# Feed-forward tail: schedule of the first down-projection weight splits on the Scalar and Vector engines around the last up-projection pair

A Trainium2 kernel in raw Bass, reviewed for correctness before it was run.

## The reference

~~~python
import jax, jax.numpy as jnp
from jax import lax
import numpy as np
D_MODEL = 2048
BATCH = 1
SEQ = 512
DEPTH = 1
GRID_W = 64
CTX_LEN = 256
MLA_HEADS = 6
MLA_NOPE = 128
MLA_ROPE = 64
MLA_V = 128
MLA_Q_LORA = 512
MLA_KV_LORA = 256
ML_HEADS = 4
ML_DH = 192
ML_CHUNK = 64
ML_CONV = 3
NA_HEADS = 4
NA_DH = 128
NA_KR = 8
NA_KC = 16
D_FF = 256 * ((8 * D_MODEL // 3 + 255) // 256)
FFN_CONV = 3
ROPE_BASE = 10000.0
EPS = 1e-6
Q_BLOCK = 128
N_MOD = 6
MLA_W = MLA_HEADS * MLA_V
ML_W = ML_HEADS * ML_DH
NA_W = NA_HEADS * NA_DH
D_MIX = MLA_W + ML_W + NA_W
IN_SIZES = (MLA_Q_LORA, MLA_KV_LORA, MLA_ROPE, ML_W, ML_W, ML_W, ML_W, 2 * ML_HEADS, 2 * ML_HEADS, NA_W, NA_W, NA_W)
D_IN = sum(IN_SIZES)
IN_OFFSETS = tuple(sum(IN_SIZES[:i + 1]) for i in range(len(IN_SIZES) - 1))
kernel_name = 'hybrid_mla_mlstm_natten_convffn_dit'
def rmsnorm(x, g):
    xf = x.astype(jnp.float32)
    y = xf * lax.rsqrt(jnp.mean(xf * xf, axis=-1, keepdims=True) + EPS)
    return (y * g.astype(jnp.float32)).astype(x.dtype)
def dwconv(x, w, b):
    k = w.shape[0]
    pad = k // 2
    y = lax.conv_general_dilated(x, w[:, None, :].astype(x.dtype), (1,), [(pad, pad)],
                                 dimension_numbers=('NWC', 'WIO', 'NWC'), feature_group_count=x.shape[-1])
    return y + b
def axial_rope(n_tokens, dim):
    t = jnp.arange(n_tokens)
    row = (t // GRID_W).astype(jnp.float32)
    col = (t % GRID_W).astype(jnp.float32)
    n_freq = dim // 4
    inv = ROPE_BASE ** (-jnp.arange(n_freq, dtype=jnp.float32) / n_freq)
    ang = jnp.concatenate([row[:, None] * inv, col[:, None] * inv], axis=-1)
    return jnp.cos(ang), jnp.sin(ang)
def apply_rope(x, cos, sin):
    xp = x.astype(jnp.float32).reshape(x.shape[:-1] + (x.shape[-1] // 2, 2))
    x1, x2 = xp[..., 0], xp[..., 1]
    y = jnp.stack([x1 * cos - x2 * sin, x1 * sin + x2 * cos], axis=-1)
    return y.reshape(x.shape).astype(x.dtype)
def ada_mod(cond, w, b):
    return jnp.split(jax.nn.silu(cond) @ w + b, N_MOD, axis=-1)
def block_attention(q, k, v, scale):
    B, S, H, dq = q.shape
    dv = v.shape[-1]
    nb = S // Q_BLOCK
    qb = jnp.moveaxis(q.reshape(B, nb, Q_BLOCK, H, dq), 1, 0)
    def attend(qi):
        s = jnp.einsum('bqhd,bkhd->bhqk', qi, k).astype(jnp.float32) * scale
        p = jax.nn.softmax(s, axis=-1).astype(v.dtype)
        return jnp.einsum('bhqk,bkhd->bqhd', p, v)
    o = lax.map(attend, qb)
    return jnp.moveaxis(o, 0, 1).reshape(B, S, H * dv)
def mla_qkv(q_lat_in, kv_lat_in, k_rope_in, q_norm, kv_norm, w_uq, w_uk, w_uv, rope):
    B, S, _ = q_lat_in.shape
    q = (rmsnorm(q_lat_in, q_norm) @ w_uq).reshape(B, S, MLA_HEADS, MLA_NOPE + MLA_ROPE)
    c_kv = rmsnorm(kv_lat_in, kv_norm)
    k_nope = (c_kv @ w_uk).reshape(B, S, MLA_HEADS, MLA_NOPE)
    v = (c_kv @ w_uv).reshape(B, S, MLA_HEADS, MLA_V)
    q_nope, q_rope = q[..., :MLA_NOPE], q[..., MLA_NOPE:]
    k_rope = k_rope_in
    if rope is not None:
        cos, sin = rope
        q_rope = apply_rope(q_rope, cos[:, None, :], sin[:, None, :])
        k_rope = apply_rope(k_rope, cos, sin)
    k_rope = jnp.broadcast_to(k_rope[:, :, None, :], (B, S, MLA_HEADS, MLA_ROPE))
    return (jnp.concatenate([q_nope, q_rope], axis=-1), jnp.concatenate([k_nope, k_rope], axis=-1), v)
def mlstm_prepare(q_in, k_in, v_in, o_in, i_in, f_in, conv_w, conv_b, i_bias, f_bias):
    B, S, _ = q_in.shape
    qk = jax.nn.silu(dwconv(jnp.concatenate([q_in, k_in], axis=-1), conv_w, conv_b))
    def heads(a):
        return a.reshape(B, S, ML_HEADS, ML_DH).transpose(0, 2, 1, 3).astype(jnp.float32)
    def gates(a, bias):
        return (a.reshape(B, S, 2, ML_HEADS) + bias).astype(jnp.float32).transpose(2, 0, 3, 1)
    q = heads(qk[..., :ML_W])
    k = heads(qk[..., ML_W:]) * (ML_DH ** -0.5)
    v = heads(v_in)
    log_i = gates(i_in, i_bias)
    log_f = jax.nn.log_sigmoid(gates(f_in, f_bias))
    o = jax.nn.sigmoid(o_in)
    return q, k, v, log_i, log_f, o
def mlstm_scan(q, k, v, log_i, log_f, state):
    B, H, S, d = q.shape
    L = ML_CHUNK
    nc = S // L
    def chunks(a):
        return jnp.moveaxis(a.reshape((B, H, nc, L) + a.shape[3:]), 2, 0)
    lower = jnp.tril(jnp.ones((L, L), dtype=bool))
    def step(carry, inp):
        C, n, m = carry
        qc, kc, vc, li, lf = inp
        b = jnp.cumsum(lf, axis=-1)
        dmat = jnp.where(lower, b[..., :, None] - b[..., None, :] + li[..., None, :], -jnp.inf)
        g = b + m[..., None]
        m_t = jnp.maximum(g, dmat.max(axis=-1))
        w_loc = jnp.exp(dmat - m_t[..., None])
        w_st = jnp.exp(g - m_t)
        a = jnp.einsum('bhtd,bhsd->bhts', qc, kc) * w_loc
        num = w_st[..., None] * jnp.einsum('bhvd,bhtd->bhtv', C, qc) + jnp.einsum('bhts,bhsv->bhtv', a, vc)
        den = w_st * jnp.einsum('bhd,bhtd->bht', n, qc) + a.sum(axis=-1)
        h = num / jnp.maximum(jnp.abs(den), jnp.exp(-m_t))[..., None]
        b_end = b[..., -1]
        e_log = b_end[..., None] - b + li
        m_new = jnp.maximum(b_end + m, e_log.max(axis=-1))
        decay = jnp.exp(b_end + m - m_new)
        e = jnp.exp(e_log - m_new[..., None])
        C_new = decay[..., None, None] * C + jnp.einsum('bhs,bhsv,bhsd->bhvd', e, vc, kc)
        n_new = decay[..., None] * n + jnp.einsum('bhs,bhsd->bhd', e, kc)
        return (C_new, n_new, m_new), h
    state, h = lax.scan(step, state, (chunks(q), chunks(k), chunks(v), chunks(log_i), chunks(log_f)))
    return state, jnp.moveaxis(h, 0, 2).reshape(B, H, S, d)
def mlstm_bidirectional(ctx_in, lat_in):
    qc, kc, vc, lic, lfc, oc = ctx_in
    ql, kl, vl, lil, lfl, ol = lat_in
    B, H, _, d = ql.shape
    h_ctx = jnp.zeros_like(qc)
    h_lat = jnp.zeros_like(ql)
    for direction in range(2):
        if direction == 1:
            flip = lambda a: jnp.flip(a, axis=2)
        else:
            flip = lambda a: a
        init = (jnp.zeros((B, H, d, d), jnp.float32), jnp.zeros((B, H, d), jnp.float32), jnp.zeros((B, H), jnp.float32))
        st_ctx, hc = mlstm_scan(flip(qc), flip(kc), flip(vc), flip(lic[direction]), flip(lfc[direction]), init)
        _, hl = mlstm_scan(flip(ql), flip(kl), flip(vl), flip(lil[direction]), flip(lfl[direction]), st_ctx)
        h_ctx = h_ctx + flip(hc)
        h_lat = h_lat + flip(hl)
    def merge(h, o):
        return (h.transpose(0, 2, 1, 3).reshape(o.shape) * o).astype(o.dtype)
    return merge(h_ctx, oc), merge(h_lat, ol)
def neighbourhood_attention(q, k, v, k_ctx, v_ctx, rpb):
    B, S, H, d = q.shape
    rows = S // GRID_W
    kr = min(NA_KR, rows)
    kc = NA_KC
    scale = d ** -0.5
    qg = q.reshape(B, rows, GRID_W, H, d)
    kg = k.reshape(B, rows, GRID_W, H, d)
    vg = v.reshape(B, rows, GRID_W, H, d)
    cols = jnp.arange(GRID_W)
    col_idx = jnp.clip(cols - kc // 2, 0, GRID_W - kc)[:, None] + jnp.arange(kc)[None, :]
    dc = col_idx - cols[:, None] + (NA_KC - 1)
    n_loc = kr * kc
    def one_row(r):
        r0 = jnp.clip(r - kr // 2, 0, rows - kr)
        kn = lax.dynamic_slice_in_dim(kg, r0, kr, axis=1)[:, :, col_idx]
        vn = lax.dynamic_slice_in_dim(vg, r0, kr, axis=1)[:, :, col_idx]
        qr = lax.dynamic_index_in_dim(qg, r, axis=1, keepdims=False)
        dr = r0 + jnp.arange(kr) - r + (NA_KR - 1)
        bias = rpb[:, dr[None, :, None], dc[:, None, :]].astype(jnp.float32)
        s_loc = jnp.einsum('bqhd,brqchd->bhqrc', qr, kn).astype(jnp.float32) * scale + bias
        s_ctx = jnp.einsum('bqhd,bkhd->bhqk', qr, k_ctx).astype(jnp.float32) * scale
        s = jnp.concatenate([s_loc.reshape(B, H, GRID_W, n_loc), s_ctx], axis=-1)
        p = jax.nn.softmax(s, axis=-1).astype(v.dtype)
        p_loc = p[..., :n_loc].reshape(B, H, GRID_W, kr, kc)
        return (jnp.einsum('bhqrc,brqchd->bqhd', p_loc, vn)
                + jnp.einsum('bhqk,bkhd->bqhd', p[..., n_loc:], v_ctx))
    o = lax.map(one_row, jnp.arange(rows))
    return jnp.moveaxis(o, 0, 1).reshape(B, S, H * d)
def token_mixers(hn_ctx, hn_lat, w_in, mla_q_norm, mla_kv_norm, mla_w_uq, mla_w_uk, mla_w_uv,
                 ml_conv_w, ml_conv_b, ml_i_bias, ml_f_bias, na_rpb, w_out, rope, need_ctx_out):
    pc = jnp.split(hn_ctx @ w_in, IN_OFFSETS, axis=-1)
    pl = jnp.split(hn_lat @ w_in, IN_OFFSETS, axis=-1)
    mq_c, mk_c, mv_c = mla_qkv(pc[0], pc[1], pc[2], mla_q_norm, mla_kv_norm, mla_w_uq, mla_w_uk, mla_w_uv, None)
    mq_l, mk_l, mv_l = mla_qkv(pl[0], pl[1], pl[2], mla_q_norm, mla_kv_norm, mla_w_uq, mla_w_uk, mla_w_uv, rope)
    mla_scale = (MLA_NOPE + MLA_ROPE) ** -0.5
    mla_lat = block_attention(mq_l, jnp.concatenate([mk_c, mk_l], axis=1), jnp.concatenate([mv_c, mv_l], axis=1), mla_scale)
    ml_ctx, ml_lat = mlstm_bidirectional(
        mlstm_prepare(pc[3], pc[4], pc[5], pc[6], pc[7], pc[8], ml_conv_w, ml_conv_b, ml_i_bias, ml_f_bias),
        mlstm_prepare(pl[3], pl[4], pl[5], pl[6], pl[7], pl[8], ml_conv_w, ml_conv_b, ml_i_bias, ml_f_bias))
    def na_heads(a):
        return a.reshape(a.shape[0], a.shape[1], NA_HEADS, NA_DH)
    nq_c, nk_c, nv_c = na_heads(pc[9]), na_heads(pc[10]), na_heads(pc[11])
    na_lat = neighbourhood_attention(na_heads(pl[9]), na_heads(pl[10]), na_heads(pl[11]), nk_c, nv_c, na_rpb)
    out_lat = jnp.concatenate([mla_lat, ml_lat, na_lat], axis=-1) @ w_out
    if not need_ctx_out:
        return None, out_lat
    mla_ctx = block_attention(mq_c, mk_c, mv_c, mla_scale)
    na_ctx = block_attention(nq_c, nk_c, nv_c, NA_DH ** -0.5)
    out_ctx = jnp.concatenate([mla_ctx, ml_ctx, na_ctx], axis=-1) @ w_out
    return out_ctx, out_lat
def conv_ffn(hn, w_up, conv_w, conv_b, w_down):
    u = dwconv(hn @ w_up, conv_w, conv_b)
    gate, val = jnp.split(u, 2, axis=-1)
    return (jax.nn.silu(gate) * val) @ w_down
def setup_inputs(seed: int = 0) -> dict:
    key = jax.random.key(seed)
    ks = jax.random.split(key, 25)
    f32 = jnp.float32
    L = DEPTH
    def nrm(i, shape, scale):
        return jax.random.normal(ks[i], shape, f32) * scale
    return {
        'x': nrm(0, (BATCH, SEQ, D_MODEL), 1.0),
        'c': nrm(1, (BATCH, D_MODEL), 1.0),
        'ctx': nrm(2, (BATCH, CTX_LEN, D_MODEL), 1.0),
        'c_ctx': nrm(3, (D_MODEL,), 1.0),
        'ada_w': nrm(4, (L, D_MODEL, N_MOD * D_MODEL), 0.5 * D_MODEL ** -0.5),
        'ada_b': nrm(5, (L, N_MOD * D_MODEL), 0.02),
        'norm1_g': 1.0 + nrm(6, (L, D_MODEL), 0.02),
        'norm2_g': 1.0 + nrm(7, (L, D_MODEL), 0.02),
        'w_in': nrm(8, (L, D_MODEL, D_IN), D_MODEL ** -0.5),
        'mla_q_norm': 1.0 + nrm(9, (L, MLA_Q_LORA), 0.02),
        'mla_kv_norm': 1.0 + nrm(10, (L, MLA_KV_LORA), 0.02),
        'mla_w_uq': nrm(11, (L, MLA_Q_LORA, MLA_HEADS * (MLA_NOPE + MLA_ROPE)), MLA_Q_LORA ** -0.5),
        'mla_w_uk': nrm(12, (L, MLA_KV_LORA, MLA_HEADS * MLA_NOPE), MLA_KV_LORA ** -0.5),
        'mla_w_uv': nrm(13, (L, MLA_KV_LORA, MLA_HEADS * MLA_V), MLA_KV_LORA ** -0.5),
        'ml_conv_w': nrm(14, (L, ML_CONV, 2 * ML_W), ML_CONV ** -0.5),
        'ml_conv_b': nrm(15, (L, 2 * ML_W), 0.02),
        'ml_i_bias': nrm(16, (L, 2, ML_HEADS), 0.1),
        'ml_f_bias': jnp.linspace(3.0, 6.0, ML_HEADS, dtype=f32) + nrm(17, (L, 2, ML_HEADS), 0.1),
        'na_rpb': nrm(18, (L, NA_HEADS, 2 * NA_KR - 1, 2 * NA_KC - 1), 0.1),
        'w_out': nrm(19, (L, D_MIX, D_MODEL), D_MIX ** -0.5),
        'ffn_w_up': nrm(20, (L, D_MODEL, 2 * D_FF), D_MODEL ** -0.5),
        'ffn_conv_w': nrm(21, (L, FFN_CONV, 2 * D_FF), FFN_CONV ** -0.5),
        'ffn_conv_b': nrm(22, (L, 2 * D_FF), 0.02),
        'ffn_w_down': nrm(23, (L, D_FF, D_MODEL), D_FF ** -0.5),
        'final_norm_g': 1.0 + nrm(24, (D_MODEL,), 0.02),
    }
def reference(x, c, ctx, c_ctx, ada_w, ada_b, norm1_g, norm2_g, w_in, mla_q_norm, mla_kv_norm,
              mla_w_uq, mla_w_uk, mla_w_uv, ml_conv_w, ml_conv_b, ml_i_bias, ml_f_bias, na_rpb, w_out,
              ffn_w_up, ffn_conv_w, ffn_conv_b, ffn_w_down, final_norm_g):
    rope = axial_rope(x.shape[1], MLA_ROPE)
    h = x
    hc = ctx
    for l in range(DEPTH):
        last = l == DEPTH - 1
        sh1, sc1, g1, sh2, sc2, g2 = ada_mod(c[:, None, :], ada_w[l], ada_b[l])
        sh1c, sc1c, g1c, sh2c, sc2c, g2c = ada_mod(c_ctx[None, :], ada_w[l], ada_b[l])
        hn_lat = rmsnorm(h, norm1_g[l]) * (1.0 + sc1) + sh1
        hn_ctx = rmsnorm(hc, norm1_g[l]) * (1.0 + sc1c) + sh1c
        mix_ctx, mix_lat = token_mixers(hn_ctx, hn_lat, w_in[l], mla_q_norm[l], mla_kv_norm[l], mla_w_uq[l],
                                        mla_w_uk[l], mla_w_uv[l], ml_conv_w[l], ml_conv_b[l], ml_i_bias[l],
                                        ml_f_bias[l], na_rpb[l], w_out[l], rope, not last)
        h = h + g1 * mix_lat
        h = h + g2 * conv_ffn(rmsnorm(h, norm2_g[l]) * (1.0 + sc2) + sh2,
                              ffn_w_up[l], ffn_conv_w[l], ffn_conv_b[l], ffn_w_down[l])
        if not last:
            hc = hc + g1c * mix_ctx
            hc = hc + g2c * conv_ffn(rmsnorm(hc, norm2_g[l]) * (1.0 + sc2c) + sh2c,
                                     ffn_w_up[l], ffn_conv_w[l], ffn_conv_b[l], ffn_w_down[l])
    return rmsnorm(h, final_norm_g)
_drawn_inputs = setup_inputs
def setup_inputs(seed=0):
    import zlib
    import numpy as np
    out = dict(_drawn_inputs(seed))
    spreads = {}
    factors = {'ctx': 3.367,
     'ada_b': 2.983,
     'norm1_g': 8.0,
     'norm2_g': 8.0,
     'mla_q_norm': 8.0,
     'mla_kv_norm': 8.0,
     'mla_w_uq': 3.843,
     'mla_w_uk': 4.146,
     'ml_conv_w': 2.955,
     'ml_conv_b': 64.0,
     'ml_i_bias': 28.896,
     'na_rpb': 8.0,
     'ffn_conv_b': 8.0,
     'final_norm_g': 8.212}
    for name, (base, spread) in spreads.items():
        noise = np.random.default_rng([zlib.crc32(name.encode()), seed]).standard_normal(out[name].shape)
        drawn = base * np.exp(spread * noise) if base else spread * noise
        out[name] = __import__('jax').numpy.asarray(drawn.astype(out[name].dtype))
    for name, factor in factors.items():
        out[name] = (out[name] * factor).astype(out[name].dtype)
    return out
~~~

## The kernel before

This version passed the check below.

Parts that the change does not touch are left out, as marked.

~~~python
from contextlib import ExitStack
import concourse.bass as bass
from concourse import mybir
F32 = mybir.dt.float32
F32R = mybir.dt.float32r
ACT = mybir.ActivationFunctionType
ALU = mybir.AluOpType
AX_X = mybir.AxisListType.X
P = 128
DM, SEQ, CTX = 2048, 512, 256
TOK = SEQ + CTX
KT = DM // P
GRID_W = 64
ROWS = SEQ // GRID_W
MLA_H, NOPE, ROPE, MLA_V, Q_LORA, KV_LORA = 6, 128, 64, 128, 512, 256
ML_H, ML_D = 4, 192
ML_W = ML_H * ML_D
HALF = ML_D // 2
NA_H, NA_D, NA_KR, NA_KC = 4, 128, 8, 16
NA_W = NA_H * NA_D
DFF = 256 * ((8 * DM // 3 + 255) // 256)
FT = DFF // P
GROUPS = 4
GT = FT // GROUPS
MLA_SCALE = float(NOPE + ROPE) ** -0.5
NA_SCALE = float(NA_D) ** -0.5
ML_SCALE = float(ML_D) ** -0.5
EPS = 1e-6
NEG = -1e30
QT = SEQ // P
KEYT = TOK // P
RPB_W = 128
RPB_C0 = GRID_W - 1 - (NA_KC - 1)
NA_QC, NA_WC = GRID_W // QT, 2 * NA_KC
NA_LOC = ROWS * NA_WC
NA_KEYS = NA_LOC + CTX
NA_FROM = (0, 8, 24, 32)
NA_KIND = (0, 1, 1, 2)
NA_EXT = NA_WC + 16
NA_ROWS = 2 * ROWS * (NA_H - 1) + ROWS
OFF = [0]
for _n in (Q_LORA, KV_LORA, ROPE, ML_W, ML_W, ML_W, ML_W, 2 * ML_H, 2 * ML_H, NA_W, NA_W, NA_W):
    OFF.append(OFF[-1] + _n)
O_QL, O_KV, O_KR, O_MQ, O_MK, O_MV, O_MO, O_I, O_F, O_NQ, O_NK, O_NV = OFF[:-1]
def _tiles(at, width):
    return [at + P * n for n in range(width // P)]
BOTH = _tiles(O_KV, KV_LORA) + [None] + _tiles(O_NK, NA_W) + _tiles(O_MK, ML_W) + _tiles(O_MV, ML_W) + _tiles(O_NV, NA_W)
LAT = _tiles(O_QL, Q_LORA) + _tiles(O_MQ, ML_W) + _tiles(O_MO, ML_W) + _tiles(O_NQ, NA_W)
IN_TILES = BOTH + LAT
NB, NI = len(BOTH), len(IN_TILES)
NFB = 4
FIRST = BOTH[:NFB] + LAT[:1]
LATER = BOTH[NFB:] + LAT[1:]
CONV = _tiles(O_MQ, ML_W) + _tiles(O_MK, ML_W)
VALS = _tiles(O_MV, ML_W) + _tiles(O_NV, NA_W)
V_COLS = P * len(VALS)
# ... lines 57 to 64 left out
KINDS = [kind_of(col) for col in LATER]
CONVS = [u for u, kind in enumerate(KINDS) if kind == "conv"]
VU = [u for u, kind in enumerate(KINDS) if kind == "value"]
def row_of(col):
    return P * IN_TILES.index(col)
R_KR = P * IN_TILES.index(None)
R_GATE = R_KR + ROPE
def positive(v):
    return not (isinstance(v, int) and v <= 0)
class Arena:
    def __init__(self, nc, base, size):
# ... lines 76 to 82 left out
GROUND = 210688
RING_F = 98304
T_W0 = 48768
T_X = 142976
QG_AT = 139264
SUMS_AT = 137216
def build_program(nc, A, out):
    outer = ExitStack()
    with outer:
        def sb(name, shape, dt=F32, ctx=outer):
            return ctx.enter_context(nc.sbuf_tensor(name, shape, dt))
        def ps(name, shape, ctx):
            return ctx.enter_context(nc.psum_tensor(name, shape, F32))
        def sem(name):
            return outer.enter_context(nc.semaphore(name))
        proj = nc.dram_tensor("proj", [NI * P, TOK], F32, kind="Internal").ap()
        mix = nc.dram_tensor("mix", [DM, SEQ], F32, kind="Internal").ap()
        vtok = nc.dram_tensor("vtok", [TOK, V_COLS], F32, kind="Internal").ap()
# ... lines 101 to 126 left out
        def front_sem(name):
            spent.append(front.enter_context(nc.semaphore(name)))
# ... lines 129 to 132 left out
def stage_front(nc, A, sb, ps, sem, pool_sem, proj, vtok, ones, eps, mod, bias_ada, g1col, g2col, gfcol, sc_ffn, lat):
    HB = KT // 2
    RING = 6
    NF = NFB + 1
    ORDER = (0, 2, 1, 3, 4)
    PIECES = (0, 2, 4, 6, 8, 10, 12, 14, 15, 16)
    ends = []
    with ExitStack() as ctx:
# ... lines 141 to 163 left out
        SPANS = ((0, SEQ), (SEQ, TOK))
# ... lines 165 to 217 left out
        REST = NI - NF
        PAIRS = REST // 2
        MID = (NB - NFB) // 2
        slot_free, done, last = [], [0, 0], [None, None]
        for e in range(NI):
            slot_free.append(last[e % 2])
            if e - NF in VU:
                last[e % 2] = (tv_ok, VU.index(e - NF) + 1)
            else:
                done[e % 2] += 1
                last[e % 2] = (stored[e % 2], 16 * done[e % 2])
        ends += [(v_st, 16 * len(VU))] + [(stored[s], 16 * done[s]) for s in range(2)]
        with nc.Block() as block:
# ... lines 231 to 236 left out
            def _(sp):
# ... lines 238 to 251 left out
                load(sp, 1, 1)
                with sp.Fori(1, PAIRS) as i:
                    load(sp, 2 * i, 0)
                    load(sp, 2 * i + 1, 1)
# ... lines 256 to 266 left out
            def _(pool):
# ... lines 268 to 292 left out
                with pool.Fori(1, KT) as k:
                    ada_rows(k)
            def split_hi(act, u, s, i):
                act.wait_ge(w_ld[s], 16 * (i + 1))
                if positive(u - 1):
# ... lines 298 to 370 left out
            def _(act):
# ... lines 372 to 409 left out
                for j in range(2, KT):
                    row_copy(j)
                    first_w_hi(j)
                    for n in range(2):
                        hn_high(j, n)
                split_hi(act, 0, 0, 0)
                act.wait_ge(tr, KT)
                for e, n in enumerate(ORDER):
# ... lines 418 to 424 left out
                act.wait_ge(pro_mm, KT)
                split_hi(act, 1, 1, 0)
                for u in range(REST):
                    if u == REST - 1:
# ... lines 429 to 438 left out
                    if u + 2 < REST:
                        split_hi(act, u + 2, u % 2, (u + 2) // 2)
                    if width_of(u) == TOK:
                        take(act, u)
                    give(act, u)
                    if u in (2 * KT + 1, 2 * KT + 2):
                        ada_copy(u - 2 * KT - 1)
            def split_lo(dve, u, s):
                dve.wait_ge(hi_ok, u + 1)
                if positive(u - 1):
# ... lines 449 to 451 left out
            def ada_step(dve, k, g):
# ... lines 453 to 456 left out
                col = cs[:, bass.ds(k, 1), 0:1].rearrange("p a b -> p (a b)")
                if isinstance(k, int) and k == 0:
                    nc.vector.tensor_scalar(acc[g], ada[g % 2], col, None, ALU.mult).then_inc(ada_ok, 1)
                else:
                    nc.vector.scalar_tensor_tensor(acc[g], ada[g % 2], col, acc[g], ALU.mult, ALU.add).then_inc(ada_ok, 1)
            @block.vector
            def _(dve):
# ... lines 464 to 489 left out
                for j in range(KT):
# ... lines 491 to 512 left out
                    for n in range(2):
                        hn_low(j, n)
                split_lo(dve, 0, 0)
                dve.wait_ge(pro_mm, KT)
                taps = 0
# ... lines 518 to 522 left out
                def outer_taps(u):
# ... lines 524 to 529 left out
                    for w in (0, 2):
                        for n, (a, b) in enumerate(spans):
# ... lines 532 to 539 left out
                            if n == 0 and w == 2 and len(spans) == 2 or w == 0 and n == len(spans) - 1:
                                dve.wait_ge(tap_ok, taps)
                for i in range(PAIRS):
                    split_lo(dve, 2 * i + 1, 1)
                    if i < KT:
                        ada_step(dve, i, 0)
                        ada_step(dve, i, 1)
                    context(2 * i)
                    outer_taps(2 * i)
                    if i < PAIRS - 1:
                        split_lo(dve, 2 * i + 2, 0)
                    if i < KT:
                        ada_step(dve, i, 2)
# ... lines 553 to 573 left out
            def product(pe, i, s, both):
                u = 2 * i + s
                pe.wait_ge(lo_ok, u + 1)
                if isinstance(u, int) and u < 2:
                    pe.wait_ge(ev_ok, 2 * (u + 1))
                else:
                    pe.wait_ge(ps_ok[s], i)
                trio = ((w_hi, hn_hi), (w_hi, hn_lo), (w_lo, hn_hi))
                if not both:
                    for k in range(KT):
                        for n, (w, x) in enumerate(trio):
# ... lines 585 to 720 left out
SM_AT = 58368
ML_AT = 99840
RING_AT = ML_AT + 81920
WORK_AT = 47360
ARENA = 203776
NSM_AT = 80128
LOADED = (MLA_H * MLA_V + ML_W) // P
LOW_EARLY = 6
SLOTS_R = 5
ORDER_R = (4, 5, 0, 1, 2, 3)
def stage_mix(nc, A, sb, ps, sem, proj, vtok, mix, ones, eps, front, spent, ends, lat, early):
    rrow = nc.dram_tensor("rrow", [2 * ML_H, KEYT, SEQ], F32, kind="Internal").ap()
# ... lines 733 to 754 left out
def stage_mla(nc, A, arena, ps, sem, proj, ones, eps, ident, rqs, rows_st, front, spent, ends, ml, lat):
# ... lines 756 to 758 left out
    QK, KK = Q_LORA // P, KV_LORA // P
    HD = NOPE + ROPE
    PAIR = MLA_H // 2
# ... lines 762 to 779 left out
    R = arena.at("l_r_rows", [36, KEYT, SEQ], 178816)
# ... lines 781 to 807 left out
    ABS, EXP, PLUS, LOG = 1, 2, 3, 4
# ... lines 809 to 816 left out
    JOBS = [("qn", h) for h in range(MLA_H)] + [("qr", i) for i in range(PAIR)] + \
# ... lines 818 to 1068 left out
def stage_heads(nc, A, arena, ps, sem, proj, vtok, mix, ident, ones, rqs, rows_st, mla, ml, na, early):
    with ExitStack() as ctx:
# ... lines 1071 to 1074 left out
        def mla_score(mm, s, h, t):
            at = slice(t * P, (t + 1) * P)
            for a, b in ((0, SEQ), (SEQ, TOK)):
                mm(s[:, a:b], q_n[:, h, at], k_n[:, h, a:b], start=True, stop=False)
                mm(s[:, a:b], q_s[:, h, at], k_rh[:, a:b], start=False, stop=False)
                last = mm(s[:, a:b], q_s[:, h, at], k_rl[:, a:b], start=False, stop=True)
            return last
        x_hi, x_lo, x_raw = early["x_hi"], early["x_lo"], early["x_raw"]
        w_hi, w_lo, w_raw = early["w_hi"], early["w_lo"], early["raw"]
# ... lines 1084 to 1238 left out
def softmax(nc, arena, at, sem, tag, heads, score, v, scale, ident, lag, s_ps, t_ps, o_ps):
    D = P
    UNITS = heads * QT
# ... lines 1242 to 1264 left out
    def tensor(pe, drain):
        SHARE = ((0, 1), (2,), (3, 4), (5,))
# ... lines 1267 to 1354 left out
def windows(nc, arena, at, sem, na, ident, s_ps, t_ps, o_ps):
    D, LAG = P, 3
    UNITS = NA_H * QT
    KT_N = NA_KEYS // P
    LOC_T = NA_LOC // P
# ... lines 1360 to 1486 left out
def mlstm(nc, arena, sem, ml, banks, ident):
    ORDER = ORDER_R
    UNITS = ML_H * KEYT
    SLOTS = SLOTS_R
    AHEAD = 3
# ... lines 1492 to 1499 left out
    HALF_BANK = SEQ // 2
# ... lines 1501 to 1681 left out
def stage_tail(nc, A, out, ground, ps, sem, ones, eps, mod, sc_ffn, gfcol, early):
    PLAIN = 4
    PAIRS = FT - PLAIN
    HK = KT // 2
    D0 = KT + 2 * PLAIN
    ud = nc.dram_tensor("u_spill", [FT, P, SEQ], F32, kind="Internal").ap()
    hd = nc.dram_tensor("h_spill", [P, KT, SEQ], F32, kind="Internal").ap()
    with ExitStack() as ctx:
# ... lines 1690 to 1765 left out
        bl_ok = sem("f_block_lo_done")
        pq_ok = sem("f_part_done")
        ra_ok = sem("f_part_copied")
        rd_ok = sem("f_part_added")
# ... lines 1770 to 1778 left out
        HALF_T = SEQ // 2
        EARLY, LATE = slice(0, HALF_T), slice(HALF_T, SEQ)
        SUM_AT = 4
# ... lines 1782 to 1785 left out
        SLOT = (0, 1, 2, 3, 0, 1, 2)
        FIRST_ORDER, ORDER = (0, 1, 2, 3, 4, 5, 6), (3, 0, 1, 2, 4, 5, 6)
        def parts_of(i):
            return FIRST_ORDER if isinstance(i, int) and i == 0 else ORDER
        def split_by(i, q):
            return 7 * i + parts_of(i).index(q) + 1
# ... lines 1792 to 1817 left out
        def turns(engine, body):
            for i in range(2):
                body(i, i, 0)
            with engine.Fori(1, PAIRS // 2 - 1) as r:
                for s in range(2):
                    body(2 * r + s, s, r)
            for s in range(2):
                body(PAIRS - 2 + s, s, PAIRS // 2 - 1)
        with nc.Block() as block:
            def load(sp, t, s, src, kt):
# ... lines 1828 to 1831 left out
            def _(sp):
# ... lines 1833 to 1862 left out
                def load_down(g, m, s):
                    t = D0 + KT * g + m
                    load(sp, t, s, A["w_down"][bass.ds(KT * g + m, 1), :, :, :], GT)
                sp.wait_ge(ts_ok, 4 * HK)
                sp.wait_ge(tl_ok, 3 * HK)
                load_blocks(1, 1)
                sp.wait_ge(lo_ok, D0)
                load_blocks(0, 0)
                load_first(0, 0)
# ... lines 1872 to 1880 left out
                for i in range(2):
                    turn(i, i)
                with sp.Fori(1, PAIRS // 2 - 1) as r:
                    for s in range(2):
                        turn(2 * r + s, s)
                last = PAIRS - 1
                sp.wait_ge(bl_ok, split_by(last - 1, 6))
                for s in range(2):
                    load_down(0, s, s)
                put_u(last - 1 + PLAIN, 0)
                for n in range(3):
                    sp.wait_ge(h_st[n], 16 if n else 16 * (KT - 2))
                sp.wait_ge(pq_ok, 7 * last + 3)
                sp.dma_start(h_low[:, 0:4, :], hd[:, 0:4, :]).then_inc(h_ld[0], 16)
                load_down(0, 2, 0)
                sp.wait_ge(u_first[2], 16 * (GT - 8))
                sp.dma_start(h_low[:, 4:KT, :], hd[:, 4:KT, :]).then_inc(h_ld[1], 16)
                put_u(last + PLAIN, 1)
                load_down(0, 3, 1)
                for g in range(GROUPS):
# ... lines 1901 to 1909 left out
            def _(pool):
# ... lines 1911 to 1929 left out
                for s in range(2):
                    add_blocks(s, s, 0)
                with pool.Fori(1, PAIRS // 2) as r:
                    for s in range(2):
                        add_blocks(2 * r + s, s, r)
                last = PAIRS - 1
                kept(GT)
                pool.wait_ge(pq_ok, 7 * last + 1)
                get_u(0, 0, 4, u_first[0])
                pool.wait_ge(pq_ok, 7 * last + 4)
                get_u(0, 4, 8, u_first[1])
                pool.wait_ge(pq_ok, 7 * last + 6)
                get_u(0, 8, GT, u_first[2])
                kept(2 * GT)
                pool.wait_ge(pq_ok, 7 * PAIRS)
                get_u(1, 0, GT, u_ld[1])
                for g in range(2, GROUPS):
                    kept((g + 1) * GT)
                    pool.wait_ge(mm_ok, D0 + KT * (g - 1))
                    get_u(g, 0, GT, u_ld[g % 2])
            def split_hi(act, t, s, i, kt):
                act.wait_ge(w_ld[s], 16 * (i + 1))
                if positive(t - 1):
# ... lines 1953 to 1968 left out
            def block_high(act, i, q, par, r):
# ... lines 1970 to 1977 left out
                if q >= 4:
                    act.wait_ge(pq_ok, 7 * i + q - 3)
                elif positive(i):
                    act.wait_ge(pq_ok, 7 * (i - 1) + (5, 6, 7, 4)[q])
                else:
                    act.wait_ge(mm_ok, D0 - 1 + q // 2)
                nc.scalar.activation(slot_of(w_hi, q), source(par, q), ACT.Copy).then_inc(bh_ok, 1)
            def part_copy(act, i, q, par):
                act.wait_ge(pq_ok, 7 * i + q + 1)
                to, at, frm, turn = {0: (0, EARLY, 0, 1), 1: (1, LATE, 2, 2), 2: (0, LATE, 0, 1), 6: (1, EARLY, 0, 2)}[q]
                if positive(i) and q < 6:
# ... lines 1989 to 2037 left out
            def _(act):
                def out_pair(i):
                    split_hi(act, 2 * i + 1, 1, i, KT)
                    square(act, 2 * i, 2 * i, 2 * i, 0, h)
                    split_hi(act, 2 * i + 2, 0, i + 1, KT)
                    square(act, 2 * i + 1, 2 * i + 1, 2 * i + 1, 1, h)
                out_pair(0)
                with act.Fori(1, KT // 2 - 1) as i:
                    out_pair(i)
                split_hi(act, KT - 1, 1, KT // 2 - 1, KT)
                for s in range(2):
                    act.wait_ge(w_ld[s], 16 * (KT // 2 + 1))
# ... lines 2050 to 2079 left out
                for k in range(HK):
                    form_high(act, 1, k)
                split_hi(act, F0 + 4, 0, F0 // 2 + 2, KT)
                middle(act, 1, 0)
                act.wait_ge(sd_ok, 2)
                for k in range(4):
                    form_high(act, 2, k)
                split_hi(act, F0 + 5, 1, F0 // 2 + 2, KT)
                middle(act, 1, 1)
                gate(act, (ev_ok, F0 + 3))
                for k in range(4, HK):
                    form_high(act, 2, k)
                split_hi(act, F0 + 6, 0, F0 // 2 + 3, KT)
                middle(act, 2, 0)
                for k in range(HK):
                    form_high(act, 4, k)
                split_hi(act, F0 + 7, 1, F0 // 2 + 3, KT)
                middle(act, 2, 1)
                gate(act, (ev_ok, F0 + 5))
                middle(act, 3, 0)
                block_high(act, 0, 0, 0, 0)
                block_high(act, 0, 1, 0, 0)
                block_high(act, 0, 2, 0, 0)
                middle(act, 3, 1)
                block_high(act, 0, 3, 0, 0)
                for k in range(HK):
                    if k == HK // 2:
                        part_copy(act, 0, 0, 0)
                    form_high(act, 6, k)
                gate(act, (ev_ok, F0 + 7))
                block_high(act, 0, 4, 0, 0)
                act.wait_ge(tl_ok, 4 * HK)
                part_copy(act, 0, 1, 0)
                block_high(act, 0, 5, 0, 0)
                part_copy(act, 0, 2, 0)
                block_high(act, 0, 6, 0, 0)
                act.wait_ge(sd_ok, 3)
                def opening(i, par, r):
                    part_copy(act, i, 0, par)
                    block_high(act, i, 4, par, r)
                    part_copy(act, i, 1, par)
                    block_high(act, i, 5, par, r)
                    part_copy(act, i, 2, par)
                    block_high(act, i, 6, par, r)
                def closing(i, par, r):
                    last = isinstance(i, int) and i == PAIRS - 1
                    if not last:
                        for q in (3, 0, 1):
                            block_high(act, i + 1, q, 1 - par, r + par)
                    else:
                        act.wait_ge(w_ld[0], 16 * (D0 // 2 + 1))
                        act.wait_ge(bl_ok, 7 * PAIRS)
                        nc.scalar.activation(down_hi[:, :, :], raw[0][:, 0:GT, :], ACT.Copy).then_inc(hi_ok, 1)
                        for j in range(GT):
                            u_high(act, 0, j)
                    block_middle(act, i, 0)
                    part_copy(act, i, 6, par)
                    if not last:
                        block_high(act, i + 1, 2, 1 - par, r + par)
                    block_middle(act, i, 1)
                    gate(act, (cv_ok, 2 * i + 1))
                def turn(i, par, r):
                    if not (isinstance(i, int) and i == 0):
                        opening(i, par, r)
                    closing(i, par, r)
                turns(act, turn)
                act.wait_ge(pq_ok, 7 * PAIRS)
                split_hi(act, D0 + 1, 1, D0 // 2, GT)
                for g in range(GROUPS):
                    final = g == GROUPS - 1
                    t = D0 + KT * g
                    i = t // 2
                    def down_pair(m):
                        if not (g == 0 and isinstance(m, int) and m == 0):
                            split_hi(act, t + 2 * m + 1, 1, i + m, GT)
                        if final:
                            square(act, t + 2 * m, KT + 3 + 2 * m, 2 * m, 0, h_low)
                        split_hi(act, t + 2 * m + 2, 0, i + m + 1, GT)
                        if final:
                            square(act, t + 2 * m + 1, KT + 4 + 2 * m, 2 * m + 1, 1, h_low)
                    if final:
                        down_pair(0)
                        with act.Fori(1, KT // 2 - 1) as m:
                            down_pair(m)
                    else:
                        for m in range(KT // 2):
                            down_pair(m)
                            if m >= 1:
                                for j in range(2 * m - 2, min(2 * m, GT)):
                                    u_high(act, g + 1, j)
                split_hi(act, t + KT - 1, 1, i + KT // 2 - 1, GT)
                nc.scalar.activation(warm[:, :], eps[:, :], ACT.Sqrt)
                square_half(act, KT - 2, EARLY, (read_ok, 3), 2 * KT + 1, h_low)
                square_half(act, KT - 1, EARLY, (read_ok, 4), 2 * KT + 2, h_low)
                root(act, 3, EARLY)
                square_half(act, KT - 2, LATE, (ev_ok, t + KT - 1), 2 * KT + 1, h_low)
                square_half(act, KT - 1, LATE, (ev_ok, t + KT), 2 * KT + 2, h_low)
                root(act, 4, LATE)
            def split_lo(dve, t, s, kt):
                dve.wait_ge(hi_ok, t + 1)
                if positive(t - 1):
                    dve.wait_ge(mm_ok, t - 1)
                nc.vector.tensor_tensor(w_lo[s][:, 0:kt, :], raw[s][:, 0:kt, :], w_hi[s][:, 0:kt, :].bitcast(F32),
                                        ALU.subtract).then_inc(lo_ok, 1)
            def split_lo_into(dve, t, to, frm, high):
                dve.wait_ge(hi_ok, t)
                nc.vector.tensor_tensor(to[:, :, :], frm[:, :, :], high[:, :, :].bitcast(F32), ALU.subtract).then_inc(lo_ok, 1)
            def outer(dve, n, s):
                t = F0 + 2 * n + s
                src = (pt if n else pf)[s]
                dve.wait_ge(mid_ok, 2 * n + s + 1)
                nc.vector.scalar_tensor_tensor(y[s][:, 1:SEQ], src[:, 0:SEQ - 1], conv[:, 2 * n + s, 0:1], y[s][:, 1:SEQ],
                                               ALU.mult, ALU.add).then_inc(left_ok, 1)
                dve.wait_ge(left_ok, 2 * n + s + 1)
                nc.vector.scalar_tensor_tensor(y[s][:, 0:SEQ - 1], src[:, 1:SEQ], conv[:, 2 * n + s, 2:3], y[s][:, 0:SEQ - 1],
                                               ALU.mult, ALU.add).then_inc(ev_ok, 1)
            def block_outer(dve, i, s):
                n = i + PLAIN
                col = bass.ds(2 * n + s, 1)
                dve.wait_ge(mid_ok, 2 * n + s + 1)
                nc.vector.scalar_tensor_tensor(y[s][:, 1:SEQ], c[s][:, 0:SEQ - 1], conv[:, col, 0:1].rearrange(
                    "p a b -> p (a b)"), y[s][:, 1:SEQ], ALU.mult, ALU.add).then_inc(cl_ok, 1)
                dve.wait_ge(cl_ok, 2 * i + s + 1)
                nc.vector.scalar_tensor_tensor(y[s][:, 0:SEQ - 1], c[s][:, 1:SEQ], conv[:, col, 2:3].rearrange(
                    "p a b -> p (a b)"), y[s][:, 0:SEQ - 1], ALU.mult, ALU.add).then_inc(cv_ok, 1)
            def times(dve, n, par, stores, done):
                dve.wait_ge(gate_ok, n + 1)
                dve.wait_ge(*done)
# ... lines 2208 to 2242 left out
            def part_add(dve, i, q, par):
                to, at, frm, copied = {3: (0, EARLY, 1, 1), 4: (1, LATE, 0, 2), 5: (0, LATE, 2, 3)}[q]
                dve.wait_ge(pq_ok, 7 * i + q + 1)
                dve.wait_ge(ra_ok, 4 * i + copied)
                nc.vector.tensor_tensor(cw[to][:, :, at], bank[par][frm][:, :].rearrange("p (a t) -> p a t", a=2), cw[to][:, :, at],
# ... lines 2248 to 2289 left out
            def _(dve):
# ... lines 2291 to 2298 left out
                def out_pair(i):
                    split_lo(dve, 2 * i + 1, 1, KT)
                    if isinstance(i, int) and i == 0:
                        dve.wait_ge(x_ld[0], 16)
                    add(dve, 2 * i, 2 * i, 0, 2, h)
                    add_square(dve, 2 * i, 2 * i, 0)
                    split_lo(dve, 2 * i + 2, 0, KT)
                    add(dve, 2 * i + 1, 2 * i + 1, 1, 2, h)
                    add_square(dve, 2 * i + 1, 2 * i + 1, 1)
# ... lines 2308 to 2312 left out
                def first_low(s):
                    dve.wait_ge(hi_ok, F0 + 1 + s)
                    nc.vector.tensor_tensor(first_lo[s][:, :, :], raw[s][:, :, :], first_hi[s][:, :, :].bitcast(F32),
                                            ALU.subtract).then_inc(lo_ok, 1)
                split_lo(dve, KT - 1, 1, KT)
                first_low(0)
                add_half(dve, KT - 2, EARLY, (half_ok, 1), 2, read_ok)
# ... lines 2320 to 2361 left out
                for k in range(HK):
                    form_low(dve, 1, k)
                split_lo(dve, F0 + 4, 0, KT)
                outer(dve, 1, 0)
                for q in (2, 4, 6):
                    for k in range(4):
                        form_sum(dve, q, k)
                for k in range(4):
                    form_low(dve, 2, k)
                split_lo(dve, F0 + 5, 1, KT)
                outer(dve, 1, 1)
                times(dve, 1, 1, 0, (ev_ok, F0 + 4))
                for q in (2, 4, 6):
                    for k in range(4, HK):
                        form_sum(dve, q, k)
                for k in range(4, HK):
                    form_low(dve, 2, k)
                split_lo(dve, F0 + 6, 0, KT)
                outer(dve, 2, 0)
                for k in range(HK):
                    form_low(dve, 4, k)
                split_lo(dve, F0 + 7, 1, KT)
                outer(dve, 2, 1)
                times(dve, 2, 0, 1, (ev_ok, F0 + 6))
                outer(dve, 3, 0)
                block_low(dve, 0, 0, 0)
                block_sum(dve, 0, 2, 0, 0)
                block_low(dve, 0, 1, 0)
                block_low(dve, 0, 2, 0)
                block_sum(dve, 0, 5, 0, 0)
                outer(dve, 3, 1)
                block_low(dve, 0, 3, 0)
                for k in range(HK):
                    form_low(dve, 6, k)
                times(dve, 3, 1, 1, (ev_ok, F0 + 8))
                dve.wait_ge(sd_ok, 3)
                block_low(dve, 0, 4, 0)
                block_low(dve, 0, 5, 0)
                block_low(dve, 0, 6, 0)
                def opening(i, par, r):
                    for q in (4, 5, 6):
                        block_low(dve, i, q, par)
                def closing(i, par, r):
                    last = isinstance(i, int) and i == PAIRS - 1
                    part_add(dve, i, 3, par)
                    if not last:
                        block_low(dve, i + 1, 3, 1 - par)
                    else:
                        split_lo_into(dve, D0 + 1, down_lo, raw[0][:, 0:GT, :], down_hi)
                        for j in range(4):
                            u_low(dve, 0, j)
                    part_add(dve, i, 4, par)
                    if not last:
                        block_low(dve, i + 1, 0, 1 - par)
                        block_sum(dve, i + 1, 2, 1 - par, r + par)
                    part_add(dve, i, 5, par)
                    fold(dve, i, 0)
                    if not last:
                        block_low(dve, i + 1, 1, 1 - par)
                    else:
                        for j in range(4, GT):
                            u_low(dve, 0, j)
                    block_outer(dve, i, 0)
                    fold(dve, i, 1)
                    if not last:
                        block_low(dve, i + 1, 2, 1 - par)
                        block_sum(dve, i + 1, 5, 1 - par, r + par)
                    block_outer(dve, i, 1)
                    times(dve, i + PLAIN, par, r + PLAIN // 2, (cv_ok, 2 * i + 2))
                def turn(i, par, r):
                    if not (isinstance(i, int) and i == 0):
                        opening(i, par, r)
                    closing(i, par, r)
                turns(dve, turn)
                split_lo(dve, D0 + 1, 1, GT)
                for g in range(GROUPS):
                    final = g == GROUPS - 1
                    t = D0 + KT * g
                    def down(m):
                        if not (g == 0 and isinstance(m, int) and m == 0):
                            split_lo(dve, t + 2 * m + 1, 1, GT)
                        add(dve, t + 2 * m, 2 * m, 0, 5, h_low)
                        if final:
                            add_square(dve, KT + 3 + 2 * m, KT + 2 + 2 * m, 0)
                        split_lo(dve, t + 2 * m + 2, 0, GT)
                        add(dve, t + 2 * m + 1, 2 * m + 1, 1, 5, h_low)
                        if final:
                            add_square(dve, KT + 4 + 2 * m, KT + 3 + 2 * m, 1)
                    if final:
                        nc.vector.memset(ssum[:, :], 0.0).then_inc(acc, 1)
                    if g == 0:
                        dve.wait_ge(h_ld[0], 16)
                    if final:
                        for m in range(2):
                            down(m)
                        with dve.Fori(2, KT // 2 - 1) as m:
                            down(m)
                    else:
                        for m in range(KT // 2):
                            if g == 0 and m == 2:
                                dve.wait_ge(h_ld[1], 16)
                            down(m)
                            if m >= 1:
                                for j in range(2 * m - 2, min(2 * m, GT)):
                                    u_low(dve, g + 1, j)
                def scaled(n):
                    k, at = item(n)[0:2]
                    nc.vector.scalar_tensor_tensor(h_low[:, k, at], h_low[:, k, at], gfcol[:, k:k + 1], rstd[:, at],
                                                   ALU.mult, ALU.mult).then_inc(fin, 1)
                split_lo(dve, t + KT - 1, 1, GT)
                add_half(dve, KT - 2, EARLY, (half_ok, 3), 5, read_ok)
                add_square_half(dve, KT - 2, EARLY, 2 * KT + 1, 2 * KT + 2)
                add_half(dve, KT - 1, EARLY, (half_ok, 4), 5, read_ok)
                add_square_half(dve, KT - 1, EARLY, 2 * KT + 2, 2 * KT + 3)
                invert(dve, 3, EARLY)
                for n in range(2 * KT):
                    if n == 1:
                        add_half(dve, KT - 2, LATE, (mm_ok, t + KT - 1), 5, ev_ok)
                    if n == 3:
                        add_square_half(dve, KT - 2, LATE, 2 * KT + 3, 2 * KT + 4)
                    if n == 9:
                        add_half(dve, KT - 1, LATE, (mm_ok, t + KT), 5, ev_ok)
                    if n == 11:
                        add_square_half(dve, KT - 1, LATE, 2 * KT + 4, 2 * KT + 5)
                    if n == KT:
                        invert(dve, 4, LATE)
                    scaled(n)
            def product(pe, t, s, ks, v_hi, v_lo, first=False, free=None, tiles=None, loaded=None, pieces=False):
                pe.wait_ge(lo_ok, t + 1)
                if free:
                    pe.wait_ge(*free)
                elif positive(t - 1):
                    pe.wait_ge(ev_ok, t - 1)
                a, b = tiles or (w_hi[s], w_lo[s])
                to = pt[s][:, :].rearrange("p (a t) -> p a t", a=2) if pieces else pt[s][:, :]
# ... lines 2497 to 2531 left out
            def part(pe, i, q, par):
                first = isinstance(i, int) and i == 0
                pe.wait_ge(bl_ok, split_by(i, q))
                to = bank[par][(0, 2, 0, 1, 0, 2, 0)[q]]
                if first and q in (1, 2, 4, 6):
                    pe.wait_ge(tl_ok, HK * {1: 1, 2: 2, 4: 3, 6: 4}[q])
                if q in (0, 1, 3):
                    if isinstance(i, int) and i < 2:
                        if first and q != 1:
                            pe.wait_ge(ev_ok, D0 - 1 + q // 3)
                    elif q == 0:
                        pe.wait_ge(ra_ok, 4 * (i - 2) + 4)
# ... lines 2544 to 2564 left out
                else:
                    wide_ones(q in (0, 1, 3), False)
                    mm = low_ones(True)
                mm.then_inc(pq_ok, 1)
            def sum_half(pe, n, at, summed):
                pe.wait_ge(acc, summed)
# ... lines 2571 to 2586 left out
            def _(pe):
# ... lines 2588 to 2607 left out
                turns(pe, parts)
                pe.wait_ge(ra_ok, 4 * (PAIRS - 1))
                pe.wait_ge(rd_ok, 3 * (PAIRS - 1))
                ks = range(GT)
                for g in range(GROUPS):
                    t = D0 + KT * g
                    def hidden(tile, at):
                        return tile if at == slice(0, SEQ) else tile[:, 0 if at == EARLY else 1, :]
# ... lines 2616 to 2619 left out
                    if g == 0:
                        product(pe, t, 0, ks, hidden_hi, hidden_lo, free=(ev_ok, D0), tiles=(down_hi, down_lo),
                                loaded={k: (ul_ok, k + 1) for k in ks}, pieces=True)
                        product(pe, t + 1, 1, ks, hidden_hi, hidden_lo, free=(ev_ok, D0), pieces=True)
                    else:
                        pe.wait_ge(ul_ok, GT * (g + 1))
                    with pe.Fori(1 if g == 0 else 0, KT // 2 - (1 if g == GROUPS - 1 else 0)) as m:
                        for s in range(2):
                            product(pe, t + 2 * m + s, s, ks, hidden_hi, hidden_lo, pieces=True)
                pe.wait_ge(ra_ok, 4 * PAIRS)
                pe.wait_ge(rd_ok, 3 * PAIRS)
                half_products(pe, t + KT - 2, ks, hidden_hi, hidden_lo, lambda: sum_half(pe, 3, EARLY, 2 * KT + 4))
                sum_half(pe, 4, LATE, 2 * KT + 6)
# ... lines 2633 to 2693 left out
def kernel(**inputs):
# ... lines 2695 to 2699 left out
    A = {n: nc.dram_tensor(f"in_{n}", v.shape, mybir.dt.from_np(v.dtype), kind="ExternalInput").ap()
         for n, v in arrays.items()}
    out = nc.dram_tensor("out_T", (DM, SEQ), F32, kind="ExternalOutput").ap()
# ... lines 2703 to 2706 left out
~~~

## The change

The down projection needs each weight tile split into a high and a low part before the TensorE can use it. This version moves the splits of the second and third down tiles into the closing of the last up-projection pair, on both ACT and DVE. The TensorE then has its next tiles ready while the last pair's convolution and gating finish. The first step of the group-0 loop skips the two splits that were already issued.

~~~diff
--- before.py
+++ after.py
@@ -2131,31 +2131,35 @@
                         act.wait_ge(bl_ok, 7 * PAIRS)
                         nc.scalar.activation(down_hi[:, :, :], raw[0][:, 0:GT, :], ACT.Copy).then_inc(hi_ok, 1)
                         for j in range(GT):
                             u_high(act, 0, j)
+                        act.wait_ge(pq_ok, 7 * PAIRS)
+                        split_hi(act, D0 + 1, 1, D0 // 2, GT)
                     block_middle(act, i, 0)
                     part_copy(act, i, 6, par)
                     if not last:
                         block_high(act, i + 1, 2, 1 - par, r + par)
+                    else:
+                        split_hi(act, D0 + 2, 0, D0 // 2 + 1, GT)
                     block_middle(act, i, 1)
                     gate(act, (cv_ok, 2 * i + 1))
                 def turn(i, par, r):
                     if not (isinstance(i, int) and i == 0):
                         opening(i, par, r)
                     closing(i, par, r)
                 turns(act, turn)
-                act.wait_ge(pq_ok, 7 * PAIRS)
-                split_hi(act, D0 + 1, 1, D0 // 2, GT)
                 for g in range(GROUPS):
                     final = g == GROUPS - 1
                     t = D0 + KT * g
                     i = t // 2
                     def down_pair(m):
-                        if not (g == 0 and isinstance(m, int) and m == 0):
+                        opening = g == 0 and isinstance(m, int) and m == 0
+                        if not opening:
                             split_hi(act, t + 2 * m + 1, 1, i + m, GT)
                         if final:
                             square(act, t + 2 * m, KT + 3 + 2 * m, 2 * m, 0, h_low)
-                        split_hi(act, t + 2 * m + 2, 0, i + m + 1, GT)
+                        if not opening:
+                            split_hi(act, t + 2 * m + 2, 0, i + m + 1, GT)
                         if final:
                             square(act, t + 2 * m + 1, KT + 4 + 2 * m, 2 * m + 1, 1, h_low)
                     if final:
                         down_pair(0)
@@ -2420,9 +2424,12 @@
                         block_low(dve, i + 1, 1, 1 - par)
                     else:
                         for j in range(4, GT):
                             u_low(dve, 0, j)
+                        split_lo(dve, D0 + 1, 1, GT)
                     block_outer(dve, i, 0)
+                    if last:
+                        split_lo(dve, D0 + 2, 0, GT)
                     fold(dve, i, 1)
                     if not last:
                         block_low(dve, i + 1, 2, 1 - par)
                         block_sum(dve, i + 1, 5, 1 - par, r + par)
@@ -2432,19 +2439,20 @@
                     if not (isinstance(i, int) and i == 0):
                         opening(i, par, r)
                     closing(i, par, r)
                 turns(dve, turn)
-                split_lo(dve, D0 + 1, 1, GT)
                 for g in range(GROUPS):
                     final = g == GROUPS - 1
                     t = D0 + KT * g
                     def down(m):
-                        if not (g == 0 and isinstance(m, int) and m == 0):
+                        opening = g == 0 and isinstance(m, int) and m == 0
+                        if not opening:
                             split_lo(dve, t + 2 * m + 1, 1, GT)
                         add(dve, t + 2 * m, 2 * m, 0, 5, h_low)
                         if final:
                             add_square(dve, KT + 3 + 2 * m, KT + 2 + 2 * m, 0)
-                        split_lo(dve, t + 2 * m + 2, 0, GT)
+                        if not opening:
+                            split_lo(dve, t + 2 * m + 2, 0, GT)
                         add(dve, t + 2 * m + 1, 2 * m + 1, 1, 5, h_low)
                         if final:
                             add_square(dve, KT + 4 + 2 * m, KT + 3 + 2 * m, 1)
                     if final:
~~~

## The check

The check is the build for the chip, then a run in the instruction-level simulator with its race detector on. The run must end, and the outputs must be finite and agree with the reference within bounds. The ways it can end:

A. it passes
B. a data race: two accesses to the same memory (SBUF, PSUM or DRAM) that nothing orders, a PSUM bank conflict among them
C. a semaphore race: a wait that different increments can meet, or an increment or clear that is not ordered with a wait and can change what the wait sees
D. deadlock or hang: instructions wait on each other for ever, whether the build finds the cycle, the simulator stops, or the run times out
E. NaN or inf turns up in an output or on the way
F. wrong values: finite, but they differ from the reference by more than the check allows
G. a read of memory that was never written or still holds another tile's data, or an access out of bounds
H. the build refuses the kernel: no space, an operand or instruction that the hardware rules do not allow, or a check of the builder such as low-precision accumulation
I. the chip stops the program with an error

## The review, before the run

Constants: `KT`=16, `FT`=44, `PLAIN`=4, `PAIRS`=40, `D0`=24, `GT`=11. The last pair is i=39 with par=1. Only that pair and group 0, m=0 change.

**Deadlock (first risk).** The new ACT order for i=39 is:
- `down_hi`, then `u_high` 0..10
- wait `pq_ok` 280, then split_hi(25)
- block_middle 0, part_copy 6
- split_hi(26), block_middle 1, gate

The new DVE order is:
- part_add 3, `down_lo`, `u_low` 0..3
- part_add 4, part_add 5, fold 0, `u_low` 4..10
- split_lo(25), block_outer 0
- split_lo(26), fold 1, block_outer 1, times

`pq_ok` 280 needs part 6 on PE. Part 6 reuses the bank that part_add 4 reads. That add sits behind `down_lo` and `u_low` 0..3, whose `down_hi` and `u_high` ACT issues before the new wait. No cycle there.

split_lo(25) needs `hi_ok` 26, which ACT gives before block_middle 0. block_middle 0 reads what fold 0 wrote, and fold 0 precedes split_lo(25) on DVE.

split_hi(26) waits `mm_ok` 25, the end of product 24. That product needs `lo_ok` 25, `ev_ok` 24, `ul_ok` up to 11, `ra_ok` 156 and `rd_ok` 117. DVE supplies all eleven `u_low` before split_lo(25), and the last two counts come from pair 38.

split_hi(26) also waits `w_ld[0]` for 16·14. SP issues `load_down(0, 2, 0)` before `put_u(last + PLAIN, 1)`, so it does not wait on the last `times`. Its predecessor `put_u(last - 1 + PLAIN, 0)` concerns pair 38 only.

block_middle 1 needs fold 1, behind split_lo(26), whose `hi_ok` 27 ACT has already given. fold 1 needs part_copy 6, which precedes split_hi(26). The chain closes.

**PSUM (least trusted place).** Previously `lo_ok` 26 came after the last `times`, so product 25 was implicitly behind every PSUM read of pair 39. Now it may run beside part_copy(39, 6). That copy reads `bank[1][0]`, so the question is where `pt[1]` lives.

The allocation is left out. The first pair's waits show it: `pe.wait_ge(ev_ok, D0 - 1 + q // 3)` asks 23 for q=0 (bank 0, tile 22, `pt[0]`) and 24 for q=3 (bank 1, tile 23, `pt[1]`). So the `pt` banks belong to par 0. Their last readers are pair 38's, covered by `ra_ok` 4·39 and `rd_ok` 3·39. Pair 39 uses `bank[1]`, and `half_products` waits for the full counts. Product 26 back into `pt[0]` still needs `ev_ok` 25.

**w_hi and w_lo.** Tile 25 overwrites slots 2 and 3. The wait `pq_ok` 7·`PAIRS` moved with the split, so every PE read of pair 39 is over; DVE inherits that through `hi_ok` 26. Tile 26 overwrites slots 0 and 1 behind `mm_ok` 25, later in PE order. Aliasing with `cw`, `c` or `y` is ruled out: in an ordinary turn block_high and block_low fill slots 3, 0, 1, 2 of the next pair while those buffers are live.

**raw.** Tile 26 reuses `raw[0]`, last read by `down_hi` and `down_lo`. The `load` body is hidden, but this reload order is unchanged. Tile 27 into `raw[1]` still comes after the last `put_u`.

**Counts.** `hi_ok`: `down_hi` makes 25, the two splits 26 and 27; `split_lo` asks t+1. `w_ld` arguments `D0 // 2` and `D0 // 2 + 1` equal the old values at m=0. `lo_ok` runs 25, 26, 27 on DVE alone. Both loops skip the two tiles exactly once; groups 1 to 3 and the `Fori` bodies do not skip.

**Python names.** `opening` inside `down_pair` and `down` is local to those functions. `turn` still sees the outer function of that name. `last` is true only for the unrolled i=39, so the runtime loop bodies gain nothing.

**Numerics and shapes.** Same instructions on the same operands with the same `GT` extent; only order changes. No new read of unwritten data.

Chances: A 0.90, B 0.04, C 0.01, D 0.03, E 0.003, F 0.01, G 0.004, H 0.002, I 0.001.

Forecast: A

## The result

The version passed the check. It also gave the right result on a Trainium2 chip.

## Which parts matter

Each of these was run through the same check:

- the change without its part at lines 2135 to 2135 (from `block_middle(act, i, 0)`) of the kernel before: deadlocked ("DeadlockException: Deadlock detected! / simulate(): machine quiescent with 7 timeline(s) still parked — deadlock: /   core 0 I-11166: parked on SemWait { wait: SyncWait { sync_type: semaphore, id: 108, ant_name: Some("f_lo_done"), wait_mode: sem_ge_reg, wait_value: None, wait_reg: Some("PE_tmp_11162") }, receive_overhead_ns: 12 }")
- the change without its part at lines 2139 to 2147 (from `block_middle(act, i, 1)`) of the kernel before: deadlocked ("DeadlockException: Deadlock detected! / simulate(): machine quiescent with 7 timeline(s) still parked — deadlock: /   core 0 I-11171: parked on SemWait { wait: SyncWait { sync_type: semaphore, id: 108, ant_name: Some("f_lo_done"), wait_mode: sem_ge_reg, wait_value: None, wait_reg: Some("PE_tmp_11167") }, receive_overhead_ns: 12 }")
- the change without its part at lines 2153 to 2153 (from `if not (g == 0 and isinstance(m, int) and m == 0):`) of the kernel before: deadlocked ("DeadlockException: Deadlock detected! / simulate(): machine quiescent with 5 timeline(s) still parked — deadlock: /   core 0 I-11130: parked on SemWait { wait: SyncWait { sync_type: semaphore, id: 108, ant_name: Some("f_lo_done"), wait_mode: sem_ge_reg, wait_value: None, wait_reg: Some("PE_tmp_11126") }, receive_overhead_ns: 12 }")

## Why

The change holds because both engines issue the two moved splits exactly once, in the same relative order. Every wait placed in front of them can be met without the work behind them.

**Counts of `hi_ok`.** In the last pair, ACT raises it with `down_hi` (25), `split_hi(act, D0 + 1, 1, D0 // 2, GT)` (26) and `split_hi(act, D0 + 2, 0, D0 // 2 + 1, GT)` (27). DVE asks for t + 1, so its splits of tiles 25 and 26 ask for 26 and 27.

**Run without the first split (part at 2135).** ACT's next increment then comes from tile 26, and it brings `hi_ok` to 26. That number releases DVE's split of tile 25 on the wrong event.
- DVE next reaches `split_lo(dve, D0 + 2, 0, GT)`, which asks for 27. `fold(dve, i, 1)` stands behind it.
- ACT, if `block_middle` 1 waits for `fold` 1 as inferred below, stands at `block_middle(act, i, 1)`, before any further split.
- The parked wait on `f_lo_done` takes its value from a PE register. That fits a `Fori` body: tiles 24 and 25 are issued outside the loop, and tile 26 is its first in group 0.

**Run without the second split and the removal after `turns` (2139 to 2147).** ACT then splits tile 25 twice and tile 26 never, so the total count is right.
- DVE waits at the split of tile 26 for 27.
- The missing increment is ACT's duplicate split, which comes after `block_middle(act, i, 1)` and `gate`.
- The gate's visible wait, `cv_ok` 79, is met by `block_outer(dve, i, 0)`, which precedes DVE's stop.
- The deadlock therefore fits `block_middle` 1 waiting for `fold` 1. Its body is left out, so this is inferred.

So ACT's split of tile 26 must come before `block_middle` 1, as it does.

**Run without the line at 2153.** Taken literally, the later guard `if not opening:` stays while its assignment is gone. The name then resolves to the enclosing `def opening(i, par, r)`. A function is truthy, so `split_hi(act, t + 2 * m + 2, 0, i + m + 1, GT)` is never issued. From step m = 1 of group 0, DVE asks for two increments per step and ACT supplies one, so the engines lock. This mechanism is read from the code; the tool shows only the deadlock.

**Other orders, read from the code and not run apart:**
- Weight buffers: `act.wait_ge(pq_ok, 7 * PAIRS)` moved together with the split of tile 25, so all matmuls of pair 39 end before `w_hi[1]` is overwritten. DVE inherits this through `hi_ok` 26. Moving the split without that wait would let it overwrite operands still in use.
- That wait cannot block its own producers. Part 6 reuses the bank that `part_add` 4 reads, and that add needs nothing behind the wait.
- PSUM: product 25 may now run beside the closing of pair 39. The first pair's wait `D0 - 1 + q // 3` suggests that `pt` lies in the par 0 banks, and pair 39 has par 1. `pe.wait_ge(ra_ok, 4 * (PAIRS - 1))` and its `rd_ok` twin cover pair 38. Product 26 waits for `ev_ok` 25, which comes after `times` on DVE.

The evidence does not settle the addresses of `pt` and `bank`, or the bodies of `fold` and `block_middle`, and `part_copy` is printed only in part. No run left out a DVE part or the `pq_ok` wait alone.

## On a chip

The check counts a PSUM bank conflict as a data race, and it reported none. On silicon, by the Trainium skill's page "PSUM — Partial Sum Buffer", TensorE and another engine meeting in one PSUM bank and quadrant ends in an error status and mostly wrong data. The stated run on a Trainium2 chip gave the right result, which speaks against it for that run. Nothing shown tells whether the new order is faster.

## The review in hindsight

The review was right. Its deciding step was to write out both engines' orders for i=39 and close the chain at "block_middle 1 needs fold 1, behind split_lo(26), whose `hi_ok` 27 ACT has already given". The two runs that disturb ACT's splits in the closing deadlock in agreement with that link.

The PSUM step was also sound. It saw that `lo_ok` 26 no longer comes after the last `times`, and it took the bank parity from `D0 - 1 + q // 3`.

One remark could have gone further: "`opening` inside `down_pair` and `down` is local". It is correct, and the review names the outer function too, but it does not say what a missing assignment would do. The flag would then be silently true, with no name error. What `fold` and `block_middle` wait for is stated as fact although their bodies are left out; the result gives no reason to doubt it.

## What to carry to other kernels

When a split or any other producer step is moved earlier, write the order of both engines around it and check that the work which meets each new wait does not itself depend, directly or through another engine, on anything behind that wait. Equal totals are not enough: in the run where one tile was split twice and the next never, the code held the right number of increments and the kernel still deadlocked, by the reading above because the last increment came too late in code order. Move the wait that protects the overwritten buffer together with the step. Check also that a flag guarding a step is assigned in its own scope when an enclosing function has the same name.
